# A change to a kernel

A Trainium2 kernel in Tile. Each change is traced through the code before it is run; then its result is given, and at the end why.

## The inputs

From the reference program:

~~~python
D_MODEL = 1024
BATCH = 1
SEQ = 512
DEPTH = 2
CHUNK = 64
QBLK = 128
POOL_WIDTH = D_MODEL
POOL_GROUPS = 4
POOL_GROUP = POOL_WIDTH // POOL_GROUPS
POOL_WINDOWS = (2, 4, 8, 16)
DIFF_QK_DIM = 128
DIFF_V_DIM = 2 * DIFF_QK_DIM
DIFF_HEADS = D_MODEL // DIFF_V_DIM
DIFF_QK_WIDTH = DIFF_HEADS * 2 * DIFF_QK_DIM
DIFF_V_WIDTH = DIFF_HEADS * DIFF_V_DIM
ROT_DIM = DIFF_QK_DIM // 4
ROPE_THETA = 500000.0
N_BRANCHES = 2
IN_WIDTH = POOL_WIDTH + 2 * DIFF_QK_WIDTH + DIFF_V_WIDTH + N_BRANCHES * D_MODEL
FFN_HIDDEN = -(-8 * D_MODEL // (3 * 256)) * 256
NORM_EPS = 1e-6
kernel_name = "hybrid_pool_diffattn_gated_block"
_drawn_inputs = setup_inputs
def setup_inputs(seed: int = 0) -> dict:
    key = jax.random.key(seed)
    ks = jax.random.split(key, 16)
    f32 = jnp.float32
    nrm = lambda k, shp, std: jax.random.normal(k, shp, f32) * std
    return {
        "x": jax.random.normal(ks[0], (BATCH, SEQ, D_MODEL), f32),
        "norm1_g": 1.0 + nrm(ks[1], (DEPTH, D_MODEL), 0.02),
        "w_in": nrm(ks[2], (DEPTH, D_MODEL, IN_WIDTH), D_MODEL ** -0.5),
        "q_norm_g": 1.0 + nrm(ks[3], (DEPTH, DIFF_QK_DIM), 0.02),
        "k_norm_g": 1.0 + nrm(ks[4], (DEPTH, DIFF_QK_DIM), 0.02),
        "lam_q1": nrm(ks[5], (DEPTH, DIFF_QK_DIM), 0.1),
        "lam_k1": nrm(ks[6], (DEPTH, DIFF_QK_DIM), 0.1),
        "lam_q2": nrm(ks[7], (DEPTH, DIFF_QK_DIM), 0.1),
        "lam_k2": nrm(ks[8], (DEPTH, DIFF_QK_DIM), 0.1),
        "subln_g": 1.0 + nrm(ks[9], (DEPTH, DIFF_V_DIM), 0.02),
        "pool_w": nrm(ks[10], (DEPTH, POOL_GROUPS, POOL_GROUP, POOL_GROUP), POOL_GROUP ** -0.5),
        "pool_scale": 1.0 + nrm(ks[11], (DEPTH, POOL_WIDTH), 0.02),
        "w_out": nrm(ks[12], (DEPTH, D_MODEL, D_MODEL), D_MODEL ** -0.5),
        "norm2_g": 1.0 + nrm(ks[13], (DEPTH, D_MODEL), 0.02),
        "w_ffn_in": nrm(ks[14], (DEPTH, D_MODEL, 2 * FFN_HIDDEN), D_MODEL ** -0.5),
        "w_ffn_out": nrm(ks[15], (DEPTH, FFN_HIDDEN, D_MODEL), FFN_HIDDEN ** -0.5),
    }
def setup_inputs(seed=0):
    import zlib
    import numpy as np
    out = dict(_drawn_inputs(seed))
    spreads = {}
    factors = {'q_norm_g': 6.743,
     'k_norm_g': 6.864,
     'lam_k2': 4.866,
     'subln_g': 5.255,
     'pool_scale': 4.975,
     'norm2_g': 3.154}
    for name, (base, spread) in spreads.items():
        noise = np.random.default_rng([zlib.crc32(name.encode()), seed]).standard_normal(out[name].shape)
        drawn = base * np.exp(spread * noise) if base else spread * noise
        out[name] = __import__('jax').numpy.asarray(drawn.astype(out[name].dtype))
    for name, factor in factors.items():
        out[name] = (out[name] * factor).astype(out[name].dtype)
    return out
~~~

## The kernel

This version passes the check below.

~~~python
import heapq
import math
from contextlib import ExitStack
import concourse.bass as bass
import concourse.tile as tile
from concourse import mybir
from concourse.masks import make_identity
from concourse._compat import with_exitstack
F32 = mybir.dt.float32
F32R = mybir.dt.float32r
BF16 = mybir.dt.bfloat16
AF = mybir.ActivationFunctionType
ALU = mybir.AluOpType
AX = mybir.AxisListType
PSUM = bass.MemoryType.PSUM
P = 128
D = 1024
S = 512
L = 2
NT = S // P
KD = D // P
QK = 128
VD = 256
CHUNK = 64
ROT = 32
HALF = ROT // 2
THETA = 500000.0
FF = 2816
EPS = 1e-6
WINDOWS = (2, 4, 8, 16)
MASKED = -3.0e38
RAWS, SPLITS = 7, 6
WARM = 11
ROUNDS = ((0, 8), (8, 16), (16, 22))
R_QG, R_LAM, R_SG = 0, 256, 768
ORDER = (3, 2, 1, 0)
HIDDEN_AT = {0: "u", 2: "m", 4: "pr", 6: "us", 8: "mj", 10: "u", 12: "m", 14: "pr", 16: "us", 18: "u", 20: "m"}
QK_WAIT, SCORE_WAIT, PROB_WAIT, AV_WAIT, NORM_WAIT, MERGE_WAIT = 20400, 33600, 25200, 11400, 15000, 15000
def weight_plan():
    plan = []
    def block(name, layer, cols, k0=0, k1=KD):
        for k in range(k0, k1, 2):
            plan.append((name, layer, k, 2, cols))
    def span(*parts):
        return [c for a, n in parts for c in range(a, a + n)]
    def qk(j):
        return span((1024 + 256 * j, 256), (2048 + 256 * j, 256))
    def vg(j):
        return span((3072 + 256 * j, 256), (5120 + 256 * j, 256))
    def ug(j):
        return span((256 * j, 256), (4096 + 256 * j, 256))
    for layer in range(L):
        def out(heads):
            for cb in range(2):
                for j in heads:
                    block("w_out", layer, span((512 * cb, 512)), 2 * j, 2 * j + 2)
        for i, j in enumerate(ORDER):
            block("w_in", layer, qk(j))
            if i >= 2:
                out(ORDER[i - 2:i - 1])
            block("w_in", layer, vg(j))
            if i:
                block("w_in", layer, ug(ORDER[i - 1]))
        block("w_in", layer, ug(ORDER[3]))
        out(ORDER[2:])
        def ffn_in(f, parts):
            cols = span((P * f, 256)), span((FF + P * f, 256))
            for k, up in parts:
                plan.append(("w_ffn_in", layer, k, 4, cols[up]))
        def ffn_out(f0, f1):
            for cb in range(2):
                block("w_ffn_out", layer, span((512 * cb, 512)), f0, f1)
        for part in ((0, 0), (4, 0)):
            for f in (0, 2):
                ffn_in(f, (part,))
        for r, (f0, f1) in enumerate(ROUNDS):
            for f in range(f0, f1, 2):
                ffn_in(f, ((0, 0), (0, 1), (4, 1), (4, 0))[1 if f < 4 else 0:3 if f < 4 else 4])
                if r and f == f0:
                    ffn_out(*ROUNDS[r - 1])
        ffn_out(*ROUNDS[-1])
    return plan
@with_exitstack
def trunk_kernel(
    ctx: ExitStack,
    tc: tile.TileContext,
    x: bass.AP,
    x_t: bass.AP,
    wts: bass.AP,
    pool_w: bass.AP,
    gains: bass.AP,
    rows: bass.AP,
    scales: bass.AP,
    tables: bass.AP,
    out: bass.AP,
):
    nc = tc.nc
    const = ctx.enter_context(tc.tile_pool(name="const", bufs=1))
    sb = ctx.enter_context(tc.tile_pool(name="sb", bufs=1))
    ps = ctx.enter_context(tc.tile_pool(name="ps", bufs=1, space=PSUM))
    def mm_ps():
        return ps.tile([P, 512], F32, name="mm", tag="mm", bufs=3)
    def s_ps():
        return ps.tile([P, 512], F32, name="sc", tag="sc", bufs=2)
    def tr_ps():
        return ps.tile([P, 512], F32, name="tr", tag="tr", bufs=2)
    oy = ps.tile([P, 2, VD], F32, name="oy", tag="oy")
    turns = [0]
    def o_ps():
        turns[0] += 1
        return oy[:, turns[0] % 2, :]
    const.tile([P, 32], F32, name="pad")
    ident = const.tile([P, P], F32, name="ident")
    tab = const.tile([P, 2 * NT * ROT + 4 * 16], F32, name="tab")
    stats = const.tile([P, 5, NT], F32, name="stats")
    mhalf = const.tile([P, 4], F32, name="mhalf")
    scale = const.tile([P, L * KD + KD], F32, name="scale")
    neglam = [const.tile([P, 1], F32, name=f"nl{i}") for i in range(L)]
    l2s = [const.tile([P, 2], F32, name=f"l2{i}") for i in range(L)]
    const.tile([P, 40], F32, name="pad2")
    cos_t = tab[:, :NT * ROT].rearrange("p (t r) -> p t r", t=NT)
    sin_t = tab[:, NT * ROT:2 * NT * ROT].rearrange("p (t r) -> p t r", t=NT)
    inv_t = tab[:, 2 * NT * ROT:].rearrange("p (j c) -> p j c", j=4)
    for tag, width, bufs in (("ss", 1, 4), ("r", 4, 4), ("ss4", 4, 4), ("st", 2, 4), ("mx", 2, 4), ("rc", 2, 4), ("sso", 1, 4),
                             ("head", 16, 2)):
        sb.tile([P, width], F32, name=tag, tag=tag, bufs=bufs)
    for tag in ("m1", "m2"):
        sb.tile([P, 4, ROT], F32, name=tag, tag=tag, bufs=2)
    res = [sb.tile([P, D], F32, name=f"res{t}", tag=f"res{t}") for t in range(NT)]
    lams = [sb.tile([P, 2, 2, QK], F32, name="lv", tag="up", bufs=2) for i in range(L)]
    sb.tile([P, 16 + S], F32, name="us", tag="us", bufs=2)
    def spread(row):
        return row.partition_broadcast(P)
    qkg, sg = {}, {}
    def head_gains(layer):
        g = sb.tile([P, 2 * QK + VD], F32, name="hg", tag=f"hg{layer}")
        qkg[layer], sg[layer] = g[:, :2 * QK], g[:, 2 * QK:]
        nc.sync.dma_start(qkg[layer], spread(rows[layer][R_QG:R_QG + 2 * QK]))
        nc.sync.dma_start(sg[layer], spread(rows[layer][R_SG:R_SG + VD]))
    def lambdas():
        for layer in range(L):
            lam_init = 0.8 - 0.6 * math.exp(-0.3 * layer)
            lv, nl = lams[layer], neglam[layer]
            lp = sb.tile([P, 2, QK], F32, name="lp", tag="qn", bufs=3)
            nc.vector.tensor_mul(lp, lv[:, :, 0, :], lv[:, :, 1, :])
            l2 = l2s[layer]
            nc.vector.tensor_reduce(l2, lp, axis=AX.X, op=ALU.add)
            nc.scalar.activation(l2, l2, AF.Exp)
            nc.vector.tensor_sub(nl, l2[:, 1:2], l2[:, 0:1])
            nc.vector.tensor_scalar_add(nl, nl, -lam_init)
    plan = weight_plan()
    at = [0]
    transfers = []
    def split(hi, lo, src):
        ins = nc.scalar.copy(hi, src)
        nc.vector.tensor_sub(lo, src, hi.bitcast(F32))
        return ins
    def split_half(hi, lo, src):
        nc.scalar.activation(hi, src, AF.Copy, scale=0.5)
        nc.vector.scalar_tensor_tensor(lo, src, 0.5, hi.bitcast(F32), op0=ALU.mult, op1=ALU.subtract)
    def piece(raw=None):
        i = at[0]
        at[0] += 1
        if raw is None:
            raw = sb.tile([P, 2, 512], F32, name="raw", tag="raw", bufs=RAWS)
        transfers.append(nc.sync.dma_start(raw.rearrange("p a b -> p (a b)"), wts[i]))
        hi = sb.tile([P, 2, 512], F32R, name="whi", tag="whi", bufs=SPLITS)
        lo = sb.tile([P, 2, 512], F32R, name="wlo", tag="wlo", bufs=SPLITS)
        split(hi, lo, raw)
        return [(hi[:, a, :], lo[:, a, :]) for a in range(2)]
    def loaded():
        i = at[0]
        at[0] += 1
        raw = sb.tile([P, 4, VD], F32, name="raw", tag="raw", bufs=RAWS)
        nc.sync.dma_start(raw.rearrange("p a b -> p (a b)"), wts[i])
        return i, raw
    def parts(src, piece_no=None):
        hi = sb.tile([P, 4, VD], F32R, name="whi", tag="whi", bufs=SPLITS)
        lo = sb.tile([P, 4, VD], F32R, name="wlo", tag="wlo", bufs=SPLITS)
        if piece_no is None:
            split(hi, lo, src)
        else:
            nc.scalar.copy(hi, src)
            nc.scalar.activation(lo, src, AF.Copy, scale=-1.0)
            nc.gpsimd.dma_start(lo.rearrange("p a b -> p (a b)"), wts[piece_no], accum_op=ALU.add)
        return hi, lo
    def wblock(n):
        return [pair for _ in range(n // 2) for pair in piece()]
    clock = [0]
    waiting = []
    count = [0]
    running = [False]
    def later(delay, what):
        heapq.heappush(waiting, (clock[0] + delay, count[0], what))
        count[0] += 1
    def run_due(done=None):
        if running[0]:
            return
        running[0] = True
        while waiting and (waiting[0][0] <= clock[0] if done is None else not done()):
            heapq.heappop(waiting)[2]()
        running[0] = False
        assert done is None or done()
    def product(acc, pairs):
        n = len(pairs)
        for i, ((ah, al), (bh, bl)) in enumerate(pairs):
            run_due()
            nc.tensor.matmul(acc, lhsT=ah, rhs=bh, start=i == 0, stop=False)
            nc.tensor.matmul(acc, lhsT=ah, rhs=bl, start=False, stop=False)
            nc.tensor.matmul(acc, lhsT=al, rhs=bh, start=False, stop=i == n - 1)
            clock[0] += 3 * acc.shape[-1]
    def pair_product(acc, a, b, start):
        for i in range(2):
            for k in range(4):
                run_due()
                ah, al = (x[:, k, i * P:(i + 1) * P] for x in a)
                bh, bl = (x[:, k, :] for x in b)
                nc.tensor.matmul(acc[:, i, :], lhsT=ah, rhs=bh, start=start and not i and not k, stop=False,
                                 skip_group_check=True)
                nc.tensor.matmul(acc[:, i, :], lhsT=ah, rhs=bl, start=False, stop=False, skip_group_check=True)
                last = nc.tensor.matmul(acc[:, i, :], lhsT=al, rhs=bh, start=False, stop=i == 1 and k == 3,
                                        skip_group_check=True)
                clock[0] += 3 * acc.shape[-1]
        return last
    def transpose(dst, src):
        nc.tensor.transpose(dst, src, ident)
        clock[0] += 2 * P
    def rsqrt_mean(ss, n, width, times=(1.0,), eps=None):
        r = sb.tile([P, width], F32, name="r", tag="r", bufs=4)
        part = width // len(times)
        for i, f in enumerate(times):
            cs = slice(i * part, (i + 1) * part)
            e = EPS / (f * f) if eps is None else eps[i]
            nc.vector.tensor_scalar(r[:, cs], ss[:, cs], 1.0 / (n * f * f), e, op0=ALU.mult, op1=ALU.add)
        nc.gpsimd.tensor_tensor(r, r, mhalf[:, :width], op=ALU.pow)
        return r
    def small(name, width=1):
        return sb.tile([P, width], F32, name=name, tag=name, bufs=4)
    ready = set()
    def need(*keys):
        run_due(lambda: all(k in ready for k in keys))
    def gain_row(i):
        g = [sb.tile([P, 512], F32, name="g", tag="tb", bufs=2) for _ in range(2)]
        for h in range(2):
            nc.sync.dma_start(g[h], spread(gains[i][h * 512:(h + 1) * 512]))
        return g
    def normed(key, t, xh, xl, g, into=None):
        xs = sb.tile([P, D], F32, name="xs", tag="mj", bufs=2)
        ss = small("ss")
        nc.scalar.activation(xs, res[t], AF.Square, accum_out=ss)
        r = rsqrt_mean(ss, D, 1)
        for half in range(2):
            cs = slice(half * 512, (half + 1) * 512)
            nc.vector.scalar_tensor_tensor(xs[:, cs], res[t][:, cs], r, g[half], op0=ALU.mult, op1=ALU.mult)
        def turn():
            tvs = []
            for half in range(2):
                tp = tr_ps()
                for i in range(4):
                    k = half * 4 + i
                    transpose(tp[:, i * P:(i + 1) * P], xs[:, k * P:(k + 1) * P])
                tv = tp.rearrange("p (k c) -> p k c", k=4)
                tvs.append(tv)
                if into is None:
                    ks = slice(half * 4, half * 4 + 4)
                    copied = split(xh[:, ks, t * P:(t + 1) * P], xl[:, ks, t * P:(t + 1) * P], tv)
            if into is not None:
                copied = into(t, tvs)
            ready.add((key, t))
            return copied
        later(NORM_WAIT, turn)
    class Quarters:
        def __init__(self):
            four = [sb.tile([P, 4, 4, VD], F32R, name="xq" + p, tag="x" + p) for p in "hl"]
            two = [sb.tile([P, 2, 4, VD], F32R, name="xr" + p, tag="qk", bufs=2) for p in "hl"]
            one = [sb.tile([P, 4, VD], F32R, name="xt" + p, tag="v", bufs=2) for p in "hl"]
            self.b11, self.b21, self.b22, self.t1 = ([x[:, i] for x in four] for i in range(4))
            self.t2, self.t3 = ([x[:, i] for x in two] for i in range(2))
            self.t4 = one
            self.raw = {}
        def put(self, t, tvs):
            cs = slice(t % 2 * P, (t % 2 + 1) * P)
            def out(to, src):
                return split(to[0][:, :, cs], to[1][:, :, cs], src)
            if t < 2:
                for half, to in ((0, self.b11), (1, self.b21)):
                    raw = sb.tile([P, 4, P], F32, name="xw", tag=f"pr{half}", bufs=2)
                    nc.scalar.copy(raw, tvs[half])
                    self.raw[t, half] = raw
                    last = out(to, raw)
                return last
            r11, r21 = self.raw[t - 2, 0], self.raw[t - 2, 1]
            def temp(tag, bufs):
                return sb.tile([P, 4, P], F32, name="xd", tag=tag, bufs=bufs)
            t1, t2, t3, t4 = temp("us", 2), temp("us", 2), temp("ta", 2), temp("ta", 2)
            nc.vector.tensor_sub(t1, tvs[0], r11)
            nc.vector.tensor_sub(t2, tvs[1], t1)
            out(self.t2, t2)
            out(self.t1, t1)
            b22 = temp("up", 2)
            nc.scalar.copy(b22, tvs[1])
            nc.vector.tensor_sub(t3, b22, tvs[0])
            out(self.b22, b22)
            out(self.t3, t3)
            nc.vector.tensor_sub(t4, r21, t2)
            return out(self.t4, t4)
    def new_xT():
        xh = sb.tile([P, KD, S], F32R, name="xh", tag="xh")
        xl = sb.tile([P, KD, S], F32R, name="xl", tag="xl")
        return xh, xl
    def pair(name, tag, n):
        return [sb.tile([P, n, S], F32R, name=name + part, tag=tag, bufs=2) for part in "hl"]
    def rotate(qn, t):
        ca = cos_t[:, t, :].unsqueeze(1).broadcast_to([P, 4, ROT])
        m1 = sb.tile([P, 4, ROT], F32, name="m1", tag="m1", bufs=2)
        m2 = sb.tile([P, 4, ROT], F32, name="m2", tag="m2", bufs=2)
        nc.vector.tensor_mul(m1, qn[:, :, :ROT], ca)
        for a in range(2):
            sa = sin_t[:, t, a * HALF:(a + 1) * HALF].unsqueeze(1).broadcast_to([P, 4, HALF])
            b = (1 - a) * HALF
            nc.vector.tensor_mul(m2[:, :, a * HALF:(a + 1) * HALF], qn[:, :, b:b + HALF], sa)
        nc.vector.tensor_add(qn[:, :, :ROT], m1, m2)
    def token(t):
        return slice(t * P, (t + 1) * P)
    nc.scalar.dma_start(scale, scales)
    cold = sb.tile([P, 512], BF16, name="cold", tag="mt", bufs=3)
    nc.vector.memset(cold, 0.0)
    loaded_table = sb.tile([P, 1], F32, name="table", tag="sso", bufs=4)
    nc.scalar.activation(loaded_table, cold[:, :1], AF.Square)
    make_identity(nc, ident)
    nc.gpsimd.memset(mhalf, -0.5)
    warm = mm_ps()
    for _ in range(WARM):
        nc.tensor.matmul(warm, lhsT=cold[:, :P], rhs=cold, start=True, stop=True)
    xh, xl = new_xT()
    wraws = [sb.tile([P, 4, 512], F32, name="raw4", tag="qk", bufs=2) for _ in range(2)]
    first_acc = [tr_ps(), tr_ps(), s_ps(), s_ps()]
    squares = []
    ones = sb.tile([P, P], F32, name="ones", tag="mt", bufs=3)
    nc.vector.memset(ones, 1.0)
    def token_stats():
        sq = sb.tile([P, S], F32, name="sq2", tag="ta", bufs=2)
        nc.vector.tensor_add(sq, squares[0][:, 0, :], squares[0][:, 1, :])
        ss = mm_ps()[:, :NT]
        for t in range(NT):
            nc.tensor.matmul(ss[:, t:t + 1], lhsT=sq[:, token(t)], rhs=ones[:, :1], start=True, stop=True)
        nc.vector.tensor_scalar(stats[:, 0, :], ss, 1.0 / D, EPS, op0=ALU.mult, op1=ALU.add)
        nc.vector.tensor_scalar_mul(stats[:, 3, :], stats[:, 0, :], EPS * QK)
        nc.vector.tensor_scalar_mul(stats[:, 4, :], stats[:, 0, :], EPS)
        nc.gpsimd.tensor_tensor(stats[:, 1, :], stats[:, 0, :], mhalf, op=ALU.pow)
        nc.vector.tensor_scalar_mul(stats[:, 2, :], stats[:, 1, :], 0.5)
    def first_step(i):
        xr = sb.tile([P, 2, S], F32, name="xr", tag="raw", bufs=RAWS)
        wr = wraws[i // 2][:, i % 2 * 2:(i % 2 + 1) * 2, :]
        hi = sb.tile([P, 2, 512], F32R, name="whi", tag="whi", bufs=SPLITS)
        lo = sb.tile([P, 2, 512], F32R, name="wlo", tag="wlo", bufs=SPLITS)
        assert at[0] == i
        at[0] += 1
        for ks in ((slice(0, 1), slice(1, 2)) if not i else (slice(0, 2),)):
            nc.sync.dma_start(xr[:, ks, :], x_t[i].rearrange("p (a s) -> p a s", a=2)[:, ks, :])
            nc.sync.dma_start(wr[:, ks, :], wts[i].rearrange("p (a s) -> p a s", a=2)[:, ks, :])
        for ks in ((slice(0, 1), slice(1, 2)) if not i else (slice(0, 2),)):
            split(hi[:, ks, :], lo[:, ks, :], wr[:, ks, :])
            for a in range(ks.start, ks.stop):
                k = 2 * i + a
                g = scale[:, L * KD + k:L * KD + k + 1]
                if k:
                    nc.scalar.activation(xh[:, k, :], xr[:, a, :], AF.Copy, scale=g)
                else:
                    nc.vector.tensor_scalar_mul(xh[:, k, :], xr[:, a, :], g)
                nc.vector.scalar_tensor_tensor(xl[:, k, :], xr[:, a, :], g, xh[:, k, :].bitcast(F32), op0=ALU.mult, op1=ALU.subtract)
        sq = sb.tile([P, 2, S], F32, name="sq", tag="mj", bufs=2)
        nc.scalar.activation(sq, xr, AF.Square)
        if i:
            nc.vector.tensor_add(squares[0], squares[0], sq)
        else:
            squares.append(sq)
        return [(2 * i + a, hi[:, a, :], lo[:, a, :]) for a in range(2)]
    def first_products(t, steps):
        for k, wh, wl in steps:
            ah, al = xh[:, k, token(t)], xl[:, k, token(t)]
            nc.tensor.matmul(first_acc[t], lhsT=ah, rhs=wh, start=not k, stop=False)
            nc.tensor.matmul(first_acc[t], lhsT=al, rhs=wh, start=False, stop=False)
            nc.tensor.matmul(first_acc[t], lhsT=ah, rhs=wl, start=False, stop=k == KD - 1)
            clock[0] += 3 * 512
    steps = [first_step(i) for i in range(KD // 2)]
    for step in steps[0] + steps[1]:
        for t in range(NT):
            first_products(t, [step])
    nc.sync.dma_start(tab, tables)
    head_gains(0)
    ready.update(("x0", t) for t in range(NT))
    rms_row = sb.tile([P, S], F32, name="rr", tag="hg1")
    def spread_rms():
        diag = sb.tile([P, S], F32, name="diag", tag="ta", bufs=2)
        for t in range(NT):
            nc.vector.tensor_scalar_mul(diag[:, token(t)], ident, stats[:, 1, t:t + 1])
        row = mm_ps()
        nc.tensor.matmul(row, lhsT=ones, rhs=diag, start=True, stop=True)
        clock[0] += 4 * S
        nc.scalar.copy(rms_row, row)
    later(2 * QK_WAIT, spread_rms)
    for layer in range(L):
        lam_init = 0.8 - 0.6 * math.exp(-0.3 * layer)
        if layer:
            head_gains(layer)
        def x_tok(t):
            return [(xh[:, k, token(t)], xl[:, k, token(t)]) for k in range(KD)]
        def x_all(t0=0, t1=NT):
            return [(xh[:, k, t0 * P:t1 * P], xl[:, k, t0 * P:t1 * P]) for k in range(KD)]
        def cut(pairs, c0, c1):
            return [(h[:, c0:c1], l[:, c0:c1]) for h, l in pairs]
        def attention(j, before, then):
            if before is not None:
                need(*((layer, before, "s", t) for t in range(NT)))
            qh, ql = pair("q", "qk", 4)
            mj = sb.tile([P, 2, S], F32, name="mj", tag="mj", bufs=2)
            def v_at(v, t):
                return v[:, t // 2, t % 2 * VD:(t % 2 + 1) * VD]
            def turn(t, qn):
                tp = tr_ps()
                for h in range(4):
                    transpose(tp[:, h * P:(h + 1) * P], qn[:, h, :])
                split(qh[:, :, token(t)], ql[:, :, token(t)], tp.rearrange("p (h c) -> p h c", h=4))
                later(SCORE_WAIT, lambda: scores(t))
            def scores(t):
                width = (t + 1) * P
                prob = []
                st = small("st", 2)
                mx = small("mx", 2)
                for c in range(2):
                    sc = s_ps()
                    product(sc[:, :width], [(
                        (qh[:, c, token(t)], ql[:, c, token(t)]), (qh[:, 2 + c, :width], ql[:, 2 + c, :width]))])
                    nc.vector.memset(sc[:CHUNK, width - CHUNK:width], MASKED)
                    nc.vector.tensor_reduce(mx[:, c:c + 1], sc[:, :width], axis=AX.X, op=ALU.max, negate=True)
                    pr = sb.tile([P, S], F32, name="pr", tag=f"pr{c}", bufs=2)
                    nc.scalar.activation(pr[:, :width], sc[:, :width], AF.Exp, bias=mx[:, c:c + 1], accum_out=st[:, c:c + 1])
                    prob.append(pr[:, :width])
                rc = small("rc", 2)
                nc.vector.reciprocal(rc, st)
                nc.vector.tensor_mul(rc[:, 1:2], rc[:, 1:2], neglam[layer])
                nc.vector.tensor_scalar_mul(prob[1], prob[1], rc[:, 1:2])
                nc.vector.scalar_tensor_tensor(prob[0], prob[0], rc[:, 0:1], prob[1], op0=ALU.mult, op1=ALU.add)
                later(PROB_WAIT, lambda: turn_prob(t, prob[0]))
                ready.add((layer, j, "s", t))
            def turn_prob(t, pr):
                tp = tr_ps()
                for k in range(t + 1):
                    transpose(tp[:, token(k)], pr[:, token(k)])
                ah = sb.tile([P, S], F32R, name="ah", tag="ah")
                al = sb.tile([P, S], F32R, name="al", tag="al")
                width = (t + 1) * P
                split(ah[:, :width], al[:, :width], tp[:, :width])
                later(AV_WAIT, lambda: weighted(t, ah, al))
            def weighted(t, ah, al):
                if (layer, j, "v", t) not in ready:
                    later(2400, lambda: weighted(t, ah, al))
                    return
                o = o_ps()
                product(o, [((ah[:, token(k)], al[:, token(k)]), (v_at(vh, k), v_at(vl, k))) for k in range(t + 1)])
                ss = small("sso")
                m = sb.tile([P, VD], F32, name="mt", tag="mt", bufs=3)
                nc.scalar.activation(m, o, AF.Square, accum_out=ss)
                r = rsqrt_mean(ss, VD, 1, (1.0 - lam_init,))
                nc.vector.scalar_tensor_tensor(m, o, r, sg[layer], op0=ALU.mult, op1=ALU.mult)
                nc.vector.scalar_tensor_tensor(m, tb[t // 2][:, t % 2, :], 1.0, m, op0=ALU.add, op1=ALU.mult)
                ready.add((layer, j, "o", t))
                later(MERGE_WAIT, lambda: turn_out(t, m))
            def turn_out(t, m):
                tp = tr_ps()
                for a in range(2):
                    transpose(tp[:, a * P:(a + 1) * P], m[:, a * P:(a + 1) * P])
                nc.scalar.copy(mj[:, :, token(t)], tp[:, :VD].rearrange("p (a c) -> p a c", a=2))
                ready.add((layer, j, "mj", t))
            at_start = not layer and j == ORDER[0]
            if not at_start:
                w = wblock(KD)
            for t in range(NT):
                if at_start:
                    acc = first_acc[t]
                    first_products(t, steps[2] + steps[3])
                    if not t:
                        token_stats()
                else:
                    need((f"x{layer}", t))
                    acc = mm_ps()
                    product(acc, list(zip(x_tok(t), w)))
                qn = sb.tile([P, 4, QK], F32, name="qn", tag="qn", bufs=3)
                ss = small("ss4", 4)
                for h in range(4):
                    nc.scalar.activation(qn[:, h, :], acc[:, h * QK:(h + 1) * QK], AF.Square, accum_out=ss[:, h:h + 1])
                r = rsqrt_mean(ss, QK, 4, (QK ** -0.5, 1.0), None if layer else [stats[:, i, t:t + 1] for i in (3, 4)])
                for h in range(4):
                    g = qkg[layer][:, h // 2 * QK:(h // 2 + 1) * QK]
                    nc.vector.scalar_tensor_tensor(
                        qn[:, h, :], acc[:, h * QK:(h + 1) * QK], r[:, h:h + 1], g, op0=ALU.mult, op1=ALU.mult)
                rotate(qn, t)
                later(15000 + 6500 * t if at_start else QK_WAIT, lambda t=t, qn=qn: turn(t, qn))
                if not t and then is not None:
                    then()
            if before is not None:
                need(*((layer, before, "o", t) for t in range(NT)))
            vh, vl = pair("v", "v", 2)
            tb = [sb.tile([P, 2, VD], F32, name="tb", tag="tb", bufs=2) for _ in range(2)]
            w = wblock(KD)
            if at_start:
                with tc.issue_after(transfers[-1].ins):
                    for i in range(L):
                        nc.sync.dma_start(lams[i].rearrange("p a b c -> p (a b c)"), spread(rows[i][R_LAM:R_LAM + 4 * QK]))
                    for t in range(NT):
                        nc.sync.dma_start(res[t], x[token(t), :])
                lambdas()
            for t in range(NT):
                acc = mm_ps()
                product(acc, list(zip(x_tok(t), w)))
                if layer:
                    split(v_at(vh, t), v_at(vl, t), acc[:, :VD])
                else:
                    rms = stats[:, 1, t:t + 1]
                    nc.scalar.activation(v_at(vh, t), acc[:, :VD], AF.Copy, scale=rms)
                    nc.vector.scalar_tensor_tensor(
                        v_at(vl, t), acc[:, :VD], rms, v_at(vh, t).bitcast(F32), op0=ALU.mult, op1=ALU.subtract)
                nc.scalar.activation(tb[t // 2][:, t % 2, :], acc[:, VD:], AF.Tanh, scale=0.5 if layer else stats[:, 2, t:t + 1])
                ready.add((layer, j, "v", t))
            return mj
        def pool_weights(j):
            raw = sb.tile([P, 2, VD], F32, name="pwr", tag="raw", bufs=RAWS)
            nc.scalar.dma_start(raw.rearrange("p a b -> p (a b)"), pool_w[layer, j])
            hi = sb.tile([P, 2, VD], F32R, name="pwh", tag="pwh")
            lo = sb.tile([P, 2, VD], F32R, name="pwl", tag="pwl")
            split(hi, lo, raw)
            return [(hi[:, a, :], lo[:, a, :]) for a in range(2)]
        def windowed(j, c, acc, uh, ul):
            window = WINDOWS[j]
            up = sb.tile([P, 16 + S], F32, name="up", tag="up", bufs=2)
            nc.vector.memset(up[:, :16], 0.0)
            if layer:
                nc.scalar.copy(up[:, 16:], acc)
            else:
                nc.vector.tensor_mul(up[:, 16:], acc, rms_row)
            prev, step, n = up, 1, 0
            while step < window:
                cur = sb.tile([P, 16 + S], F32, name="us", tag="us", bufs=2)
                nc.vector.memset(cur[:, :16], 0.0)
                nc.vector.tensor_add(cur[:, 16:], prev[:, 16:], prev[:, 16 - step:16 + S - step])
                prev, step, n = cur, step * 2, n + 1
            head = sb.tile([P, 16], F32, name="head", tag="head", bufs=2)
            nc.vector.tensor_mul(head, prev[:, 16:32], inv_t[:, j, :])
            nc.vector.scalar_tensor_tensor(
                prev[:, 32:], prev[:, 32:], 1.0 / window, up[:, 32:], op0=ALU.mult, op1=ALU.subtract)
            nc.vector.tensor_sub(prev[:, 16:32], head, up[:, 16:32])
            split(uh[:, c, :], ul[:, c, :], prev[:, 16:])
        def merged(j, mj, mh, ml):
            w = wblock(KD)
            pw = pool_weights(j)
            uh, ul = pair("u", "u", 2)
            for c in range(2):
                acc = mm_ps()
                product(acc, list(zip(cut(w, c * P, (c + 1) * P), x_all())))
                windowed(j, c, acc, uh, ul)
            gates = []
            for c in range(2):
                acc = mm_ps()
                product(acc, list(zip(cut(w, VD + c * P, VD + (c + 1) * P), x_all())))
                ta = sb.tile([P, S], F32, name="ta", tag="ta", bufs=2)
                if layer:
                    nc.scalar.activation(ta, acc, AF.Tanh, scale=0.5)
                else:
                    nc.vector.tensor_mul(ta, acc, rms_row)
                    nc.scalar.activation(ta, ta, AF.Tanh, scale=0.5)
                gates.append(ta)
            need(*((layer, j, "mj", t) for t in range(NT)))
            for c in range(2):
                y = mm_ps()
                product(y, list(zip(cut(pw, c * P, (c + 1) * P), [(uh[:, a, :], ul[:, a, :]) for a in range(2)])))
                ta = gates[c]
                k = KD * layer + 2 * j + c
                nc.vector.scalar_tensor_tensor(ta, ta, 1.0, y, op0=ALU.add, op1=ALU.mult)
                nc.vector.scalar_tensor_tensor(ta, ta, scale[:, k:k + 1], mj[:, c, :], op0=ALU.mult, op1=ALU.add)
                split_half(mh[:, c, :], ml[:, c, :], ta)
        def add_out(pairs, t, cb, parts=1, store=False):
            n = 512 // parts
            for i in range(parts):
                here = mm_ps()[:, :n]
                product(here, [(a, (b[0][:, i * n:(i + 1) * n], b[1][:, i * n:(i + 1) * n])) for a, b in pairs])
                cs = slice(cb * 512 + i * n, cb * 512 + (i + 1) * n)
                nc.vector.tensor_add(res[t][:, cs], here, res[t][:, cs])
                if store:
                    nc.sync.dma_start(out[token(t), cs], res[t][:, cs])
        hidden = {}
        def swiglu(to, h, gate, up):
            th = sb.tile([P, 2, VD], F32, name="th", tag="tb", bufs=2)
            nc.scalar.activation(th, gate, AF.Tanh, scale=0.5)
            nc.vector.scalar_tensor_tensor(th, th, 1.0, gate, op0=ALU.add, op1=ALU.mult)
            nc.vector.scalar_tensor_tensor(th, th, 0.5, up, op0=ALU.mult, op1=ALU.mult)
            cs = slice(h * VD, (h + 1) * VD)
            for i in range(2):
                split(to[i][0][:, cs], to[i][1][:, cs], th[:, i, :])
        def hidden_pair(f0):
            tag = HIDDEN_AT[f0]
            if tag in ("u", "m", "mj"):
                hh, hl = (sb.tile([P, 2, S], F32R, name="f" + part, tag=tag, bufs=2) for part in "hl")
                return [(hh[:, i, :], hl[:, i, :]) for i in range(2)]
            tags = (("pr0", 2), ("pr1", 2)) if tag == "pr" else (("up", 2), ("us", 2))
            out = []
            for tg, bufs in tags:
                out.append([sb.tile([P, S], F32R, name="f" + part, tag=tg, bufs=bufs) for part in "hl"])
            return out
        class Ffn:
            def __init__(self, f0):
                self.f0 = f0
                self.sets = {}
            def gate_raw(self, k):
                if k:
                    self.n12, self.r12 = loaded()
                else:
                    self.n11, self.r11 = loaded()
            def gate(self, k, piece_no=None):
                self.sets[1 + k] = parts(self.r12 if k else self.r11, piece_no)
            def sums(self, a12=False):
                _, r21 = loaded()
                n22, r22 = loaded()
                if a12:
                    self.gate_raw(1)
                s1 = sb.tile([P, 4, VD], F32, name="ws", tag="raw", bufs=RAWS)
                if a12:
                    self.gate(0, self.n11)
                nc.vector.tensor_add(s1, r21, r22)
                nc.vector.tensor_sub(r21, self.r11, r21)
                nc.vector.tensor_sub(self.r11, s1, self.r11)
                self.sets[6] = parts(self.r11)
                if not a12:
                    self.sets[4] = parts(r22, n22)
                self.sets[5] = parts(s1)
                if a12:
                    self.gate(1, self.n12)
                else:
                    self.sets[7] = parts(r21)
                nc.vector.tensor_sub(self.r12, self.r12, self.r11)
                if a12:
                    self.sets[7] = parts(r21)
                self.sets[3] = parts(self.r12)
                if a12:
                    self.sets[4] = parts(r22, n22)
                self.to = hidden_pair(self.f0)
                for i in range(2):
                    hidden[self.f0 + i] = self.to[i]
            def temp(self, tag, bufs=1):
                return sb.tile([P, 2, VD], F32, name="c" + tag, tag=tag, bufs=bufs)
            def p(self, n, acc, start=True):
                q = quarters[-1]
                x = {1: q.b11, 2: q.b21, 3: q.b22, 4: q.t4, 5: q.t1, 6: q.t2, 7: q.t3}[n]
                return pair_product(acc, self.sets[n], x, start)
            def first(self):
                self.a = s_ps().rearrange("p (i c) -> p i c", i=2)
                self.p(1, self.a)
                self.x1 = self.temp("qn", 3)
                nc.scalar.copy(self.x1, self.a)
            def second(self):
                self.p(2, self.a, False)
            def rest(self, second=False):
                b, c = (mm_ps().rearrange("p (i c) -> p i c", i=2) for _ in range(2))
                self.p(6, b)
                x2 = self.temp("qn", 3)
                nc.vector.tensor_add(x2, b, self.x1)
                self.p(5, c)
                p5 = self.temp("ah")
                nc.scalar.copy(p5, c)
                if second:
                    self.second()
                self.p(7, b, False)
                x3 = self.temp("ta", 2)
                nc.vector.tensor_add(x3, b, self.x1)
                third = self.p(3, c, False)
                c22 = self.temp("pwl")
                nc.vector.tensor_add(c22, x3, p5)
                c12 = self.temp("al")
                nc.vector.tensor_add(c12, c, x2)
                swiglu(self.to, 1, c12, c22)
                d = tr_ps().rearrange("p (i c) -> p i c", i=2)
                with tc.issue_after(third.ins):
                    self.p(4, d)
                c21 = self.temp("pwh")
                nc.vector.tensor_add(c21, d, x3)
                swiglu(self.to, 0, self.a, c21)
        quarters, early = [], []
        def project_out(heads, last):
            w = [wblock(2 * len(heads)) for cb in range(2)]
            if last:
                quarters.append(Quarters())
                g = gain_row(2 * layer + 1)
                early.extend(Ffn(f0) for f0 in (0, 2))
                for f in early:
                    f.gate_raw(0)
                for f in early:
                    f.gate_raw(1)
                for f in early:
                    f.gate(0, f.n11)
                for f in early:
                    f.gate(1)
            for t in range(NT):
                for cb in range(2):
                    add_out([((ms[j][0][:, a, token(t)], ms[j][1][:, a, token(t)]), w[cb][2 * i + a])
                             for i, j in enumerate(heads) for a in range(2)], t, cb)
                if last:
                    normed(f"h{layer}", t, None, None, g, quarters[-1].put)
        ms, mjs = {}, {}
        def mix(i):
            j = ORDER[i]
            if i == 2:
                need(*((layer, ORDER[3], "s", t) for t in range(NT)))
                ms[j] = pair("m", "qk", 4)
            else:
                ms[j] = pair("m", "m", 2)
            merged(j, mjs[j], *ms[j])
        for i, j in enumerate(ORDER):
            then = (lambda: project_out(ORDER[i - 2:i - 1], False)) if i >= 2 else None
            mjs[j] = attention(j, ORDER[i - 1] if i else None, then)
            if i:
                mix(i - 1)
        mix(3)
        project_out(ORDER[2:], True)
        def ffn_in(f0):
            x = Ffn(f0)
            x.gate_raw(0)
            x.sums(True)
            x.first()
            x.rest(True)
        def ffn_start():
            need(*((f"h{layer}", t) for t in range(2)))
            for x in early:
                x.first()
            for x in early:
                x.second()
            need(*((f"h{layer}", t) for t in range(2, 4)))
            for x in early:
                x.sums()
            for x in early:
                x.rest()
        def ffn_out(f0, f1, last):
            nonlocal xh, xl
            for cb in range(2):
                w = wblock(f1 - f0)
                if last and cb and layer + 1 < L:
                    xh, xl = new_xT()
                    g = gain_row(2 * layer + 2)
                for t in range(NT):
                    end = last and layer == L - 1
                    add_out([((hidden[f][0][:, token(t)], hidden[f][1][:, token(t)]), w[f - f0]) for f in range(f0, f1)],
                            t, cb, 2 if end and cb and t == NT - 1 else 1, end)
                    if last and cb and not end:
                        normed(f"x{layer + 1}", t, xh, xl, g)
        for r, (f0, f1) in enumerate(ROUNDS):
            for f in range(f0, f1, 2):
                if f >= 4:
                    ffn_in(f)
                elif not f:
                    ffn_start()
                if r and f == f0:
                    ffn_out(*ROUNDS[r - 1], False)
        ffn_out(*ROUNDS[-1], True)
    assert at[0] == len(plan) and not waiting
def constants():
    import numpy as np
    f = np.float32
    pos = np.arange(S, dtype=f)
    inv_freq = np.power(f(THETA), -np.arange(0, ROT, 2, dtype=f) / f(ROT)).astype(f)
    ang = pos[:, None] * inv_freq[None, :]
    cos, sin = np.cos(ang).astype(f), np.sin(ang).astype(f)
    def by_token(a):
        return a.reshape(NT, P, ROT).transpose(1, 0, 2).reshape(P, NT * ROT)
    a = by_token(np.concatenate([cos, cos], 1))
    b = by_token(np.concatenate([-sin, sin], 1))
    c = np.stack([f(1) / np.minimum(np.arange(16, dtype=f) + f(1), f(w)) for w in WINDOWS])
    c = np.broadcast_to(c.reshape(1, -1), (P, 64))
    return np.ascontiguousarray(np.concatenate([a, b, c], 1).astype(f))
def kernel(**inputs):
    import numpy as np
    import concourse.bacc as bacc
    from concourse.bass_utils import run_bass_kernel_spmd
    given = {k: np.asarray(v) for k, v in inputs.items()}
    plan = weight_plan()
    wts = np.empty((len(plan), P, 2, 512), np.float32)
    for i, (name, layer, k, n, cols) in enumerate(plan):
        part = given[name][layer][k * P:(k + n) * P, cols]
        wts[i] = part.reshape(n, P, len(cols)).transpose(1, 0, 2).reshape(P, 2, 512)
    pool_w = given["pool_w"].reshape(L, 4, 2, P, VD).transpose(0, 1, 3, 2, 4)
    gains = np.stack([given["norm1_g"], given["norm2_g"]], 1).reshape(L * 2, D)
    rows = np.concatenate(
        [given[n] for n in ("q_norm_g", "k_norm_g", "lam_q1", "lam_k1", "lam_q2", "lam_k2", "subln_g")], 1)
    arrays = {
        "in_x": given["x"].reshape(S, D),
        "in_x_t": given["x"].reshape(S, KD // 2, 2, P).transpose(1, 3, 2, 0).reshape(KD // 2, P, 2 * S),
        "in_wts": wts.reshape(len(plan), P, 1024),
        "in_pool_w": pool_w.reshape(L, 4, P, 2 * VD),
        "in_gains": gains,
        "in_rows": rows,
        "in_scales": np.concatenate([given["pool_scale"].reshape(L * KD, P), given["norm1_g"][0].reshape(KD, P)]).T,
        "in_tables": constants(),
    }
    arrays = {k: np.ascontiguousarray(v) for k, v in arrays.items()}
    nc = bacc.Bacc("TRN2", target_bir_lowering=False, num_devices=1, dynamic_dma_scratch_size=1024)
    args = [nc.dram_tensor(k, v.shape, mybir.dt.from_np(v.dtype), kind="ExternalInput").ap() for k, v in arrays.items()]
    args.append(nc.dram_tensor("out_0", (S, D), F32, kind="ExternalOutput").ap())
    with tile.TileContext(nc) as tc:
        trunk_kernel(tc, *args)
    r = run_bass_kernel_spmd(nc, [arrays], core_ids=[0])
    return r.results[0]["out_0"].reshape(1, S, D)
~~~

## The check

Each version is built for the chip and then run in the instruction-level simulator with its race detector on. The run must end, and the outputs must be finite and agree with the reference within bounds. A version can fail by a data race, a semaphore race, a deadlock, NaN or inf, wrong values, a read of memory that it has not written, or a refusal by the build. The simulator fills memory that was never written with NaN and refuses most reads of bytes that still belong to an earlier tile. Tile gives a tile its slot at its first write; tiles of one tag take their slots in the order in which the code first writes them, while other ready work may be reordered; a deadlock over slots is found when the kernel is built.

## Change 1, to the kernel above

~~~diff
--- before.py
+++ after.py
@@ -151,9 +151,11 @@
     plan = weight_plan()
     at = [0]
     transfers = []
+    last_hi, last_lo = [], []
+    first_v = []
     def split(hi, lo, src):
         ins = nc.scalar.copy(hi, src)
-        nc.vector.tensor_sub(lo, src, hi.bitcast(F32))
+        last_lo[:] = [nc.vector.tensor_sub(lo, src, hi.bitcast(F32))]
         return ins
     def split_half(hi, lo, src):
         nc.scalar.activation(hi, src, AF.Copy, scale=0.5)
@@ -166,7 +168,7 @@
         transfers.append(nc.sync.dma_start(raw.rearrange("p a b -> p (a b)"), wts[i]))
         hi = sb.tile([P, 2, 512], F32R, name="whi", tag="whi", bufs=SPLITS)
         lo = sb.tile([P, 2, 512], F32R, name="wlo", tag="wlo", bufs=SPLITS)
-        split(hi, lo, raw)
+        last_hi[:] = [split(hi, lo, raw)]
         return [(hi[:, a, :], lo[:, a, :]) for a in range(2)]
     def loaded():
         i = at[0]
@@ -399,7 +401,7 @@
         nc.tensor.matmul(row, lhsT=ones, rhs=diag, start=True, stop=True)
         clock[0] += 4 * S
         nc.scalar.copy(rms_row, row)
-    later(2 * QK_WAIT, spread_rms)
+    later(4 * QK_WAIT, spread_rms)
     for layer in range(L):
         lam_init = 0.8 - 0.6 * math.exp(-0.3 * layer)
         if layer:
@@ -421,7 +423,11 @@
                 tp = tr_ps()
                 for h in range(4):
                     transpose(tp[:, h * P:(h + 1) * P], qn[:, h, :])
-                split(qh[:, :, token(t)], ql[:, :, token(t)], tp.rearrange("p (h c) -> p h c", h=4))
+                with ExitStack() as behind:
+                    if at_start and t:
+                        for ins in first_v:
+                            behind.enter_context(tc.issue_after(ins))
+                    split(qh[:, :, token(t)], ql[:, :, token(t)], tp.rearrange("p (h c) -> p h c", h=4))
                 later(SCORE_WAIT, lambda: scores(t))
             def scores(t):
                 width = (t + 1) * P
@@ -505,12 +511,12 @@
             tb = [sb.tile([P, 2, VD], F32, name="tb", tag="tb", bufs=2) for _ in range(2)]
             w = wblock(KD)
             if at_start:
+                first_v.extend(i.ins for i in last_hi + last_lo)
                 with tc.issue_after(transfers[-1].ins):
                     for i in range(L):
                         nc.sync.dma_start(lams[i].rearrange("p a b c -> p (a b c)"), spread(rows[i][R_LAM:R_LAM + 4 * QK]))
                     for t in range(NT):
                         nc.sync.dma_start(res[t], x[token(t), :])
-                lambdas()
             for t in range(NT):
                 acc = mm_ps()
                 product(acc, list(zip(x_tok(t), w)))
@@ -523,6 +529,8 @@
                         v_at(vl, t), acc[:, :VD], rms, v_at(vh, t).bitcast(F32), op0=ALU.mult, op1=ALU.subtract)
                 nc.scalar.activation(tb[t // 2][:, t % 2, :], acc[:, VD:], AF.Tanh, scale=0.5 if layer else stats[:, 2, t:t + 1])
                 ready.add((layer, j, "v", t))
+            if at_start:
+                lambdas()
             return mj
         def pool_weights(j):
             raw = sb.tile([P, 2, VD], F32, name="pwr", tag="raw", bufs=RAWS)
~~~

### Trace

1. The diff, hunk by hunk.
 - New lists `last_hi`, `last_lo`, `first_v`. `split` records its vector `tensor_sub` in `last_lo`.
 - `piece` records the scalar copy of its split in `last_hi` (tags `whi`/`wlo`).
 - `later(2 * QK_WAIT, spread_rms)` becomes `4 * QK_WAIT`. It touches `rms_row`, `diag` (tag `ta`), `ones` (tag `mt`) and an `mm` bank.
 - `turn` at the start, for t of 1 or more, wraps the q/k split in `issue_after` on `first_v`.
 - `first_v` is filled after `w = wblock(KD)`, and `lambdas()` leaves that place.
 - `lambdas()` is now called after the V loop. It writes `l2s`, `neglam` and `lp` (tag `qn`, 3 bufs) and reads `lams` (tag `up`).

2. Recording. `first_v.extend(i.ins for i in last_hi + last_lo)` runs after four pieces. `split` returns the `nc.scalar.copy` instruction, so `last_hi` holds the last piece's copy, and `last_lo` holds the matching `tensor_sub`, with no other split in between. Both lists are non-empty. No `turn` can run before that, because `first_products` and `wblock` never call `run_due` and `need` is skipped when `at_start` holds. The names are defined in time.

3. Does `issue_after` close a cycle? The splits of turns 1 to 3 wait in queue order for the V weight splits. Those take whi/wlo tiles 5 to 8 over 6 slots, so tiles 7 and 8 need the slots of steps 0 and 1, whose readers are matmuls issued before `attention`. Raws number 4 `xr` plus 4 pieces over 7 slots, so the eighth reuses step 0's `xr`, read by the copies and squares of `first_step`. None of these depends on a turn. Closed: the edges all point backwards in the written order.

4. Delay of `spread_rms`. The clock before `later`: 4 k values x 4 tokens x 1536 = 24576. It is due at 24576 + 81600 = 106176. The first reader of `rms_row` is `windowed` in `mix(0)`, after the second `attention`. That attention starts with `need((0, 3, "s", t))`, which pops in due order until scores(3) is done. Whether scores(3) comes later than 106176 needs the clock, so it follows.

5. Clock in the first QK loop. Each t adds 4 x 1536 = 6144.
 - t=0: clock 30720, turn(0) due 30720 + 15000 = 45720.
 - t=1: clock 36864, turn(1) due + 21500 = 58364.
 - t=2: clock 43008, turn(2) due + 28000 = 71008.
 - t=3: clock 49152, turn(3) due + 34500 = 83652.

6. Clock in the V loop. `product(acc, list(zip(x_tok(t), w)))` has 8 pairs per t, 32 in all, each 3 x 512 = 1536, with `run_due()` before each pair.
 - Pair 0, clock 49152: turn(0) runs, four transposes add 1024, giving 50176. `later(SCORE_WAIT, lambda: scores(t))` sets scores(0) at 83776.
 - Pair 6, clock 50176 + 9216 = 59392: turn(1), then 60416. scores(1) due 94016.
 - Pair 13, clock 60416 + 10752 = 71168: turn(2), then 72192. scores(2) due 105792.
 - Pair 21, clock 72192 + 12288 = 84480: turn(3) (83652), then 85504. scores(3) due 119104. The `while` goes on: 83776 <= 85504, so scores(0) runs here, at t=2, k=5 of the V loop.
 - scores(0) adds 2 x 384, giving 86272. Pair 27, clock 95488: scores(1) (94016) runs too.

7. Step 4 resumed: spread_rms (106176) is popped before scores(3) (119104), so `rms_row` is written before `windowed`. `ones` sits in tag `mt` with 3 slots, after `cold`. The first `m` comes from weighted(0): turn_prob(0) is due at 86272 + 25200 = 111472, so weighted(0) comes later than the spread in the heap. `stats[:, 1]` was written in `token_stats`. Closed.

8. Moved `lambdas()`. Who writes `neglam[0]` before its first read? The reader in `scores` is `nc.vector.tensor_mul(rc[:, 1:2], rc[:, 1:2], neglam[layer])`. By step 6 it is written out at pair 21 of the V loop. The only writers of the tile are `nc.vector.tensor_sub(nl, l2[:, 1:2], l2[:, 0:1])` and the `tensor_scalar_add` after it, both inside `lambdas()`. The call now stands after `for t in range(NT)` of the V loop, past pair 31. `neglam = [const.tile([P, 1], F32, name=f"nl{i}") ...]` has no memset and no DMA. Before the change the call preceded pair 0, so the write came first.

9. Could reordering rescue it? Dependencies are drawn from the access history in the written order. The multiply by `neglam[0]` finds no earlier writer, and the later `tensor_sub` becomes a write after a read, so it is placed behind scores(0) and scores(1). The read therefore meets bytes that nothing has written. If it were let through, the NaN fill would go through `rc[:, 1:2]` into `prob[1]` and then `prob[0]`, so a NaN stands only behind the unwritten read. The tile also has no slot from a first write at that point, which is the same fault seen earlier.

10. Other effects of the move. `lp` in tag `qn` now comes after all four `qn` tiles have their turns written, which only loosens it. `lams` keep two `up` slots, and the next `up` tiles come in `windowed`, after `lambdas()`. These close.

11. Ranking. The edges, the longer delay and the tags hold. The read of `neglam[0]` by scores(0), and again by scores(1), before `lambdas()` is traced is fixed by the host-side clock and holds on every schedule. The forecast is a failure by a read of never-written memory; NaN or a build-time complaint about the same tile is the less likely label.

Verdict before the run: it reads memory that it has not written, or goes out of bounds (chance of passing: 3 in 100).

### Result

The version read memory that it had not written, or went out of bounds.

~~~text
RuntimeError: Attempt to read data for sbuf tensor nl0_71 (id: 11) accessed memory that's uninitialized
~~~

## Trying a fix

Steps 8 and 9 found it: `nl0` in the message is `neglam[0]`, read by the multiply in `scores(0)` at t=2, k=5 of the V loop. A repair needs `lambdas()` traced earlier; the end of t=1 is the last loop boundary before that and keeps most of the deferral.

~~~diff
--- before.py
+++ after.py
@@ -530,6 +530,6 @@
                 nc.scalar.activation(tb[t // 2][:, t % 2, :], acc[:, VD:], AF.Tanh, scale=0.5 if layer else stats[:, 2, t:t + 1])
                 ready.add((layer, j, "v", t))
-            if at_start:
-                lambdas()
+                if at_start and t == 1:
+                    lambdas()
             return mj
         def pool_weights(j):
~~~

The call follows pair 15 and precedes pair 21, so both `neglam` tiles have their writers before any `scores` is traced. The two `lp` tiles are the fifth and sixth `qn` tiles over 3 slots, and turns 0 to 2 are already traced, so their slots can free. The `lams` reads still precede `windowed`. The run stopped in the simulator, so the build had accepted the edges; a race behind the first fault is the remaining risk, and a small one. Chance of passing: 90 in 100.

The patched version passed the check.

The pass confirms that writing `neglam[0]` between pairs 15 and 21 cures the uninitialized read; the patched version was not run on a chip. It adds no `issue_after` edge of its own and keeps the queue edges and the later `spread_rms`. It gives up part of the deferral: `lambdas()` is traced before V iterations 2 and 3 again. The text before the run said that this place keeps most of the deferral; it keeps half, 16 of the 32 pairs. Those other hunks passed only together, and none was tested alone.

## Why change 1 failed

The rule comes from the code and the message: dependencies follow the order in which the code is traced, so a read traced before every writer of its tile has nothing to wait for, and the later `tensor_sub(nl, ...)` can only be ordered after it.

Before the change, `lambdas()` stood ahead of pair 0, and that place alone protected the read.

By the code a chip would also be harmed (not run): the second softmax would be scaled by whatever bytes the tile held.

The trace in hindsight. Steps 6 and 8 decided it, and both hold: the clock gives the read's place in the V loop, and the printed lines give the writer's.

One sentence in step 9 was a guess: "The tile also has no slot from a first write at that point". The message reports uninitialized bytes in a placed sbuf tensor, so the program was built and ran into the read; it shows no slot refusal. Its ending, "which is the same fault seen earlier", has nothing behind it: no earlier fault is shown. The message also settles the doubt in step 11 over NaN or a build-time complaint.

The failing version reached the simulator, so its build had found no deadlock over the slots of steps 3 and 10; the run stopped before it could test the rest of steps 3, 7 and 10. The patched version passed with the edges of step 3 and the delay of step 7 in place, which agrees with both closures. Step 10 argued for a call behind the whole V loop, a place that the patched version does not use.

To carry over. When a setup call is moved later in code whose deferred work is popped by a host-side clock, compute the clock at which each reader of its outputs is popped, and check that the call is still traced before the first one.
